# A change to a kernel

A Trainium2 kernel in raw Bass. Each change is traced through the code before it is run; then its result is given, and at the end why.

## The inputs

From the reference program:

~~~python
D_MODEL = 1024
BATCH = 1
SEQ = 512
DEPTH = 2
MLA_HEADS = 4
QK_NOPE_DIM = 128
QK_ROPE_DIM = 64
QK_HEAD_DIM = QK_NOPE_DIM + QK_ROPE_DIM
V_HEAD_DIM = 128
Q_LORA_RANK = 256
KV_LORA_RANK = 128
ROPE_THETA = 10000.0
SB_HEADS = 4
SB_HEAD_DIM = 128
D_FF = 2816
CONV_WIDTH = 3
BLOCK_Q = 128
SUB = 16
N_SUB = BLOCK_Q // SUB
EPS = 1e-6
N_MOD = 6
MLA_WIDTH = MLA_HEADS * V_HEAD_DIM
SB_WIDTH = SB_HEADS * SB_HEAD_DIM
IN_SPLITS = (Q_LORA_RANK, KV_LORA_RANK, QK_ROPE_DIM, SB_WIDTH, SB_WIDTH, SB_WIDTH, D_MODEL, D_MODEL)
D_IN = sum(IN_SPLITS)
IN_SPLIT_POINTS = [sum(IN_SPLITS[:i + 1]) for i in range(len(IN_SPLITS) - 1)]
CTX_LEN = 256
GRID_W = 64
N_MIXERS = 2
N_HEADS = 16
N_KV_HEADS = 4
HEAD_DIM = D_MODEL // N_HEADS
KV_GROUP = N_HEADS // N_KV_HEADS
ROPE_PAIRS_PER_AXIS = HEAD_DIM // 4
Q_BLOCK = 128
CONV_WIDTH_2 = 31
CONV_PAD = CONV_WIDTH_2 // 2
D_FF_2 = (((8 * D_MODEL + 2) // 3 + 255) // 256) * 256
N_CONV_LAYERS = (DEPTH + N_MIXERS - 1) // N_MIXERS
def setup_inputs(seed=0):
    out = dict(first_inputs(seed))
    for name, value in second_inputs(seed + 1).items():
        if name != "x":
            out[name + "_2"] = value
    return out
def setup_inputs(seed=0):
    import zlib
    import numpy as np
    out = dict(_drawn_inputs(seed))
    spreads = {}
    factors = {'g_norm1': 8.0,
     'b_in': 6.863,
     'g_q_lat': 8.0,
     'g_kv_lat': 8.0,
     'g_q_head': 8.0,
     'g_k_head': 8.0,
     'g_norm2': 6.708,
     'b_conv': 6.88,
     'conv_b_pw1_2': 64.0,
     'conv_b_dw_2': 200.0,
     'conv_ln_g_2': 23.632,
     'conv_ln_b_2': 64.0,
     'conv_b_pw2_2': 64.0,
     'attn_q_g_2': 64.0,
     'attn_k_g_2': 64.0,
     'ctx_2': 4.085,
     'c_ctx_2': 4.177,
     'b_mod_2': 8.0,
     'norm_g_2': 6.834,
     'conv_w_pw1_2': 2.775,
     'conv_w_dw_2': 2.767,
     'attn_wq_2': 2.731,
     'attn_wk_2': 2.722}
    for name, (base, spread) in spreads.items():
        noise = np.random.default_rng([zlib.crc32(name.encode()), seed]).standard_normal(out[name].shape)
        drawn = base * np.exp(spread * noise) if base else spread * noise
        out[name] = __import__('jax').numpy.asarray(drawn.astype(out[name].dtype))
    for name, factor in factors.items():
        out[name] = (out[name] * factor).astype(out[name].dtype)
    return out
~~~

## The kernel

This version passes the check below. Parts that the changes do not touch are left out, as marked.

~~~python
import math
import numpy as np
import concourse.bass as bass
from concourse import mybir
ALU = mybir.AluOpType
ACT = mybir.ActivationFunctionType
AX = mybir.AxisListType
F32 = mybir.dt.float32
F32R = mybir.dt.float32r
I32 = mybir.dt.int32
P = 128
EPS = 1e-6
# ... lines 13 to 18 left out
        self.at = {}
# ... lines 20 to 25 left out
    def mark(self, name, *event, by=1):
        self.raised[name] = self.raised.get(name, 0) + by
        assert (name, event) not in self.at, (name, event)
        self.at[name, event] = self.raised[name]
        return self.sems[name], by
    def ready(self, name, *event):
        if self.known is None:
            return self.sems[name], self.at.get((name, event), 1)
        return self.sems[name], self.known[name, event]
def constants(theta, rope_half, seq, grid_w, pairs):
    i = np.arange(P)
    cols, at = [], {}
    def put(name, a):
        at[name] = (sum(c.shape[1] for c in cols), a.shape[1])
# ... lines 40 to 60 left out
def write(nc, a, out, tally):
    mark, ready = tally.mark, tally.ready
    _, SEQ, D = a["x"].shape
    CTX = a["ctx_2"].shape[1]
    DEPTH = a["w_in"].shape[0]
    KD = D // P
# ... lines 67 to 72 left out
    QT = SEQ // P
    KVH, HD = 4, 64
# ... lines 75 to 78 left out
    CUTS = np.cumsum([0, 256, 128, 64, 512, 512, 512, D, D]).tolist()
    C_QL, C_KV, C_KR, C_Q, C_K, C_V, C_GM, C_GS, _ = CUTS
# ... lines 81 to 92 left out
    def vector(name, src, n, dup=False):
# ... lines 94 to 139 left out
    RAW, WS, TM = 3, 3, 3
    raw = [sb(f"raw{i}", [8 * P]) for i in range(RAW)]
    Wh = [sb(f"Wh{i}", [8 * P], F32R) for i in range(WS)]
    Wl = [sb(f"Wl{i}", [8 * P], F32R) for i in range(WS)]
    SV, SY, ST, SR = (sb(n, [SEQ]) for n in ("stat_v", "stat_y", "stat_t", "stat_r"))
# ... lines 145 to 150 left out
    v_ctx = sb("v_ctx", [CTX // P, KVH * HD])
# ... lines 152 to 159 left out
    def at(name, kb, shape, dt=F32):
# ... lines 161 to 202 left out
    PE_FIRST = TAPS - 4 * QUADS
# ... lines 204 to 217 left out
    KT = (SEQ + CTX) // P
    q_parts = at("q_parts", 0, [2 * KD, SEQ], F32R)
    k_hi, k_lo = at("k_hi", 32, [KVH, SEQ + CTX], F32R), at("k_lo", 44, [KVH, SEQ + CTX], F32R)
    v_parts = at("v_parts", 56, [KT, KVH, 3, HD], F32R)
# ... lines 222 to 242 left out
    for row, n, src, dup in vec_rows:
# ... lines 244 to 253 left out
    for n in (["bank_full%d" % b for b in range(8)] + ["bank_free%d" % b for b in range(8)]
              + ["raw_in%d" % r for r in range(RAW)]
# ... lines 256 to 259 left out
    slabs, split_no, release = [], {}, {}
    def full(job):
        return ready("bank_full%d" % bank_of[job], *job)
    def free(job):
        return tally.sems["bank_free%d" % bank_of[job]], use_of[job]
# ... lines 265 to 268 left out
    def bank(job, n=SEQ):
# ... lines 270 to 278 left out
    attention_jobs = ([("k2", "x", p) for p in range(KVH // 2)] + [("v2", "x", i) for i in range(2)]
                      + [("q2", "x", j) for j in range(KD)])
    CTX_HEADS = KVH // 2 + 2
# ... lines 282 to 285 left out
        return tag[1][-1] if tag[0] == "post" else "c" if tag[-1] == "c" else "x"
    def h_of(tag):
        if tag[-1] != "c":
            return Hh, Hl
        return HC[0 if tag[0:2] == ("n", 1) else 56]
# ... lines 291 to 300 stand in the diff
    block = block_cm.__enter__()
    NS = {"x": SEQ, "c": CTX}
    SUMMED = ([("n2", l) for l in range(DEPTH)] + [("n1", 1), ("n", 0, "x"), ("n", 0, "c"), ("post", ("att", "x")), ("post", ("ffn", 1, "x"))]
              + [("post", (*y, x)) for y in (("conv",), ("ffn", 0)) for x in "xc"])
    BY_TOKEN = [t for t in SUMMED if t != ("post", ("ffn", 1, "x"))]
    @block.tensor
    def _(pe):
        def begin(job, ring="work"):
            if ring in ("work", "pair"):
                size = 2 if ring == "pair" else 1
                b = turn_of["work"]
                b += b % size
                b %= 6
                turn_of["work"] = (b + size) % 6
            else:
                b, size = {"stat": 6, "mod": 7}[ring], 1
            begin_at(job, b, size)
        def begin_at(job, b, size):
            bank_of[job] = b
            use_of[job] = uses[b] = uses.get(b, 0) + 1
            for x in range(b, b + size):
                if holder.get(x):
                    pe.wait_ge(*free(holder[x]))
                holder[x] = job
        def slab(key, src, k, w, kind="split"):
            slabs.append((key, src if isinstance(src, list) else [(0, w, src)], k, w, kind))
            split_no[key] = len(split_no)
            pe.wait_ge(*low_ready(key))
            i = split_no[key] % WS
            w *= 2 if kind == "twice" else 1
            return (Wh[i][:, 0:k * w].rearrange("p (k c) -> p k c", k=k),
                    Wl[i][:, 0:k * w].rearrange("p (k c) -> p k c", k=k))
# ... lines 333 to 338 left out
        def gemm(job, w, xh, xl, n, cols=slice(0, P), start=True, stop=True, each=None):
# ... lines 340 to 353 left out
        def both(job, w, i, cols, x, c, first, last, streams="xc"):
# ... lines 355 to 359 left out
        def linear_both(job, src, c_tag, kind="split"):
# ... lines 361 to 431 left out
        def stat(job, parts, n, matrix="ones"):
# ... lines 433 to 577 left out
        def last_turns(j):
            tag = ("post", ("ffn", 1, "x"))
            job, ev = ("ss", tag), (tag, j)
            if j == 0:
                pe.wait_ge(*ready("x_new", ("att", "x"), KD - 1))
# ... lines 583 to 587 left out
            if j > 0:
                pe.wait_ge(*ready("y_gained", j - 1))
                to_tokens(("yt", j - 1), sl[(j - 1) % 2][:, :])
            if j == KD - 1:
# ... lines 592 to 599 left out
                pe.wait_ge(*ready("y_gained", j))
# ... lines 601 to 640 left out
        def down(name, w_src, half, n, stat_tag, after=None):
# ... lines 642 to 669 left out
        def conv_both():
            for j in range(KD):
                w = {x: a["conv_w_pw1_2"][0, :, c0 + j * P:c0 + (j + 1) * P] for x, c0 in (("a", 0), ("g", D))}
                if j == 0:
                    third = a["conv_w_pw1_2"][0, :, P:2 * P]
                    linear_trio_both(("n", 0, "x"), *((("pw1" + x, "x", j), w[x], "split") for x in "ag"),
                                     (("pw1a", "x", 1), third, "split"))
# ... lines 677 to 680 left out
            for c in range(KD):
                if c == KD - 1:
                    quad_taps(c)
                for s, ring in (("x", "stat"), ("c", "mod")):
                    if c == 0:
                        begin(("mean", s), ring)
                    pe.wait_ge(*free(("taps", c)))
                    at_s = slice(0, SEQ) if s == "x" else slice(C_AT, SPAN)
# ... lines 689 to 695 left out
            linear_pair_both(("ln", "x"), *((("pw2", "x", j), pw2(j), "split") for j in range(2)))
# ... lines 697 to 702 left out
        def quad_taps(j):
            job = ("taps", j)
            begin(job, "pair")
            pe.wait_ge(*ready("shifted", j, 3, 3))
            pe.wait_ge(*ready("tap_weights", j))
            b, first = bank_of[job], (pe_from(j) - PE_FIRST) // 4
            for at_s, o in ((slice(0, SEQ), PS[:, b, :]), (slice(C_AT, SPAN), PS[:, b + 1, PAD:PAD + CTX])):
                for q in range(first, QUADS):
                    lag = 4 * (q - first)
                    for g in range(4):
                        mm = pe.matmul(o[32 * g:32 * g + 32, :], WQ[j % 2][:, q, g, :],
                                       UQ[:, g, at_s.start + lag:at_s.stop + lag], start=q == first, stop=q == QUADS - 1,
# ... lines 715 to 718 left out
                norm_stat(tag, c, n)
        def attention_inputs():
            tag, c_tag = ("n", 1, "x"), ("n", 1, "c")
            wk = lambda p: a["attn_wk_2"][0, :, p * P:(p + 1) * P]
# ... lines 723 to 729 stand in the diff
                        linear_both(job, a["attn_wv_2"][0, :, g * P:(g + 1) * P], c_tag)
                    else:
                        linear(job, job, a["attn_wq_2"][0, :, g * P:(g + 1) * P], SEQ)
                one = jobs[i - 1]
                if one[0] == "v2":
# ... lines 735 to 748 stand in the diff
            stat(("ss", "k2", "c", g), [(("k2", "c", g), 0, P, True, True)], CTX, "blocks")
        def values_turned(job, n):
            begin(("turned", *job))
            pe.wait_ge(*free(("v2", "x", job[-1]) if job[0] == "v2" else job))
            for t in range(n // P):
                c = slice(t * P, (t + 1) * P)
                src = (vt[job[-1] % 2] if job[0] == "v" else head_in(job) if job[1] == "x" else vt_c[job[-1]])
                mm = pe.transpose(bank(("turned", *job))[:, c], src[:, c], const("ident"))
            mm.then_inc(*fill(("turned", *job)))
        def latents(l):
            w_in, tag = a["w_in"][l], ("n1", l)
            linear_pair(tag, SEQ, (("kv", l), w_in[:, C_KV:C_KR], "split"), (("kr", l), w_in[:, C_KR:C_Q], "twice"))
# ... lines 761 to 768 left out
        def up_latents(l):
# ... lines 770 to 772 left out
            for h in range(HEADS):
                job = ("kn", l, h)
                begin(job)
                c = slice(2 * h * P, (2 * h + 1) * P)
                three(bank(job), w[0][:, 0, c], w[1][:, 0, c], kv_h[:, :], kv_l[:, :], True, True).then_inc(*fill(job))
            wv = [x[:, 0, :].rearrange("p (h two c) -> p h two c", h=HEADS, two=2)[:, :, 1, :] for x in w]
            for t in range(QT):
                job, tile = ("vm", l, t), slice(t * P, (t + 1) * P)
                begin(job)
# ... lines 782 to 788 left out
            for pair in range(2):
# ... lines 790 to 796 left out
                for h in range(2):
                    job = ("qn", l, 2 * pair + h)
                    begin(job)
                    gemm(job, w, ql_h, ql_l, SEQ, slice(h * P, (h + 1) * P)).then_inc(*fill(job))
                job = ("qr", l, pair)
                begin(job)
                gemm(job, w, ql_h, ql_l, SEQ, slice(2 * P, 3 * P)).then_inc(*fill(job))
# ... lines 804 to 839 left out
        def stick_breaking(l):
# ... lines 841 to 852 left out
            def y(h):
# ... lines 854 to 856 left out
                if h == 0:
                    pe.wait_ge(*free(("turned", "v", l, HEADS - 1)))
# ... lines 859 to 912 left out
        def merge(l):
            w_in, tag = a["w_in"][l], ("n1", l)
            for p in range(KD // 2):
# ... lines 916 to 918 left out
                for b, w_src, yh, yl in (("bm", "w_branch_mla", yml_h, yml_l), ("bs", "w_branch_sb", ysb_h, ysb_l)):
# ... lines 920 to 923 left out
                    for i in range(2):
                        job = (b, l, 2 * p + i)
                        begin(job)
                        gemm(job, w, yh, yl, SEQ, slice(i * P, (i + 1) * P)).then_inc(*fill(job))
                    release[key] = full(job)
                    mods()
        def ffn_1(l):
            tag = ("n2", l)
            for half in range(2):
                for f in range(half * FH, (half + 1) * FH):
                    w = [a["w_up"][l][:, (s * FC + f) * P:(s * FC + f + 1) * P] for s in range(2)]
                    if f == 0:
                        linear_pair(tag, SEQ, *((("up", l, s, f), w[s], "split") for s in range(2)))
# ... lines 937 to 939 left out
                down(("dn", 1, l, "x"), a["w_down"][l], half, SEQ,
                     ("n1", l + 1) if l + 1 < DEPTH else ("n", 0, "x"))
                if l == 1 and half == 0:
                    mods_at["load c"] = len(slabs)
                    load_x("c")
        def gqa_attend():
            tiles = [(h, i) for h in range(G_HEADS) for i in range(QT)]
            def scores(n, h, i):
# ... lines 948 to 956 stand in the diff
                    mm = pe.matmul(PS[:, b + 1, 0:CTX], q, k[:, g, SEQ:], start=k is k_hi, stop=k is k_lo,
                                   skip_group_check=True)
                mm.then_inc(*fill(job))
            def turn(n, h, i):
                job, rest = ("pt2", h, i), ("pt2_ctx", n // 2)
                begin_at(job, 4 + n % 2, 1)
                pe.wait_ge(*ready("p2_scaled", h, i))
                for kb in range(QT):
                    c = slice(kb * P, (kb + 1) * P)
                    mm = pe.transpose(bank(job)[:, c], p2[n % 5][:, c], const("ident"))
                mm.then_inc(*fill(job))
                if n % 2 == 1:
                    begin_at(rest, 6, 1)
# ... lines 970 to 974 left out
            def pv(u):
                h, half = u // 2, u % 2
                job, g = ("y2", h), h * KVH // G_HEADS
                if half == 0:
                    begin(job, "mod")
# ... lines 980 to 982 left out
                for kb in range(KT):
                    v = v_parts[:, kb, g, h % 2:h % 2 + 2, :].rearrange("p b d -> p (b d)")
                    pe.matmul(o, v, pt2_hi[u % 2][:, kb, :], start=kb == 0, stop=False, skip_group_check=True)
                    mm = pe.matmul(o, v, pt2_lo[u % 2][:, kb, :], start=False, stop=kb == KT - 1, skip_group_check=True)
                mm.then_inc(*(fill(job) if half == 1 else mark("pt2_used", u)))
# ... lines 988 to 993 stand in the diff
                    turn(n - 4, *tiles[n - 4])
            for j in range(KD):
                job = ("wo2", j)
                begin(job)
                w = slab(job, k_p(a["attn_wo_2"][0, :, j * P:(j + 1) * P]), KD, P)
                parts = lambda i: ready("y2_low", i)
# ... lines 1000 to 1005 left out
        def vec_columns(tiles, event):
            pe.wait_ge(*ready(event))
            for v0 in range(tiles[0], tiles[-1] + 1, 4):
                job = ("vec", v0)
                begin(job)
# ... lines 1011 to 1029 left out
        for l in range(DEPTH):
# ... lines 1031 to 1036 left out
            for j in range(KD):
                job = ("wo", l, j)
                begin(job)
# ... lines 1040 to 1073 left out
    def halves(slab, src, dst):
        _, _, k, w, kind = slab
        if kind != "twice":
            return src[:, 0:k * w], dst[:, 0:k * w]
        return (src[:, 0:k * w].rearrange("p (k c) -> p k c", k=k).unsqueeze(2).broadcast_to([P, k, 2, w]),
                dst[:, 0:2 * k * w].rearrange("p (k e c) -> p k e c", k=k, e=2))
    @block.vector
    def _(dve):
# ... lines 1082 to 1087 left out
        sr, newton = {"x": None, "c": None}, {"x": None, "c": None}
        tmp_free, tmp_n = {}, {"one": 0, "both": 0}
        def after(inst, name, *event):
            inst.then_inc(*mark(name, *event))
            return tally.sems[name], tally.at[name, event]
        def own(inst):
            chain_n[0] += 1
            return after(inst, "dve_chain", chain_n[0])
        def ahead(key):
            for k, i in slabs_ahead(key, done):
                mod_work(done[0])
                if by_pool(k):
                    continue
                src, high = halves(slab_of[k], raw[number[k] % RAW], Wh[i])
                _, low = halves(slab_of[k], raw[number[k] % RAW], Wl[i])
                dve.wait_ge(*ready("w_high", k))
                dve.tensor_tensor(low, src, high.bitcast(F32), ALU.subtract).then_inc(*mark("w_low", k))
        def mod_work(slab_n):
            while mod_events and mod_events[0][2] <= slab_n:
                what, block_of, _, r = mod_events.pop(0)
# ... lines 1108 to 1111 left out
        def mod_sum(block_of, r):
# ... lines 1113 to 1119 left out
            else:
                dve.wait_ge(*ready("mod_sum", block_of, r - 1))
                one = dve.scalar_tensor_tensor(acc, mod_w[:, :], c, acc, ALU.mult, ALU.add)
# ... lines 1123 to 1150 left out
        def rstd(job, n, count):
            s = stream(job)
            tag, by_token = job[1], job[1] in BY_TOKEN
            v, y, t, r = (TOKENS if by_token else STATS)[s]
            n = n // P if by_token else n
            sums_over[job] = count, newton[s]
            dve.wait_ge(*ready("stat_ln", job))
            if newton[s]:
                dve.wait_ge(*newton[s])
            dve.tensor_scalar(v[:, 0:n], bank(job, n), 1.0 / count, EPS, ALU.mult, ALU.add).then_inc(*empty(job))
            dve.wait_ge(*free(job))
            dve.wait_ge(*ready("stat_y", job))
            done_ = own(dve.tensor_tensor(t[:, 0:n], y[:, 0:n], y[:, 0:n], ALU.mult))
            dve.wait_ge(*done_)
            done_ = own(dve.scalar_tensor_tensor(t[:, 0:n], v[:, 0:n], -0.5, t[:, 0:n], ALU.mult, ALU.mult))
            dve.wait_ge(*done_)
            if sr[s] and not by_token:
                dve.wait_ge(*sr[s])
            root_ = dve.scalar_tensor_tensor(r[:, 0:n], t[:, 0:n], 1.5, y[:, 0:n], ALU.add, ALU.mult)
            done_ = after(root_, "stat_r", tag) if by_token else own(root_)
            dve.wait_ge(*done_)
            newton[s] = done_
# ... lines 1173 to 1183 left out
        def norm_to_h(tag, n, g, sh, gains=None, ring="one", rooted=False):
            s = stream(("ss", tag))
            high, lo = h_of(tag)
# ... lines 1187 to 1193 left out
            def low(c):
# ... lines 1195 to 1232 left out
        def post_norm(tag, n, src, gg, ring="one"):
# ... lines 1234 to 1258 left out
        def conv_both():
# ... lines 1260 to 1312 left out
            for s in ("x", "c"):
                tag, n, slot = ("ln", s), NS[s], {}
                high, lo = h_of(tag)
# ... lines 1316 to 1390 left out
        def last_norm():
            job = ("ss", ("post", ("ffn", 1, "x")))
# ... lines 1393 to 1399 left out
            done_ = own(dve.tensor_tensor(t, y, y, ALU.mult))
            dve.wait_ge(*done_)
            done_ = own(dve.scalar_tensor_tensor(t, v, -0.5, t, ALU.mult, ALU.mult))
            dve.wait_ge(*done_)
            done_ = own(dve.scalar_tensor_tensor(r, t, 1.5, y, ALU.add, ALU.mult))
# ... lines 1405 to 1407 left out
            for i in range(QT):
                dve.scalar_tensor_tensor(XT[:, i, :], YT[:, i, :], r[:, i:i + 1], XT[:, i, :], ALU.mult, ALU.add)\
                   .then_inc(*mark("out_rows", i))
        def copy_tokens(job, n):
            dst = v_sb if job[0] == "v" else v_ctx
            job, c = ("turned", *job), job[-1]
# ... lines 1414 to 1416 left out
        def rope(job, buf, n):
            dve.wait_ge(*full(job))
            i, o = tmp(("rope", job))
            dve.tensor_tensor(o[:, 0:n], bank(job, n), turnS[:, 0:n], ALU.mult).then_inc(*empty(job))
            t = own(dve.tensor_tensor(buf, buf, turnC[:, 0:n], ALU.mult))
            dve.wait_ge(*t)
            dve.wait_ge(*free(job))
            tmp_free[i] = after(dve.tensor_tensor(buf, buf, o[:, 0:n], ALU.add), "rotated", job)
            return tmp_free[i]
        def attention_inputs():
            norms_to_h("n", 1, "one")
# ... lines 1428 to 1450 stand in the diff
            one = v_parts[:, 0:QT, 2 * c:2 * c + 2, :, :]
            dve.tensor_tensor(one[:, :, :, 1, :], bank(("turned", *job), n).rearrange("p (t g d) -> p t g d", t=QT, g=2),
                              one[:, :, :, 0, :].bitcast(F32), ALU.subtract)
            i = dve.tensor_copy(one[:, :, :, 2, :], one[:, :, :, 0, :].bitcast(F32))
            i.then_inc(*empty(("turned", *job)))
        def low_parts(job):
            name, _, g = job
            src = head_in(job)
            dve.wait_ge(*ready("high_parts", job))
            if name == "k2":
                for e in range(2):
                    at_e = slice(e * HD, (e + 1) * HD)
                    for d in range(2):
                        i = dve.tensor_tensor(k_lo[d * HD:(d + 1) * HD, 2 * g + e, 0:SEQ], src[at_e, :],
                                              k_hi[at_e, 2 * g + e, 0:SEQ].bitcast(F32), ALU.subtract)
            else:
                for e in range(2):
                    at_h, at_l = slice(e * HD, (e + 1) * HD), slice((1 - e) * HD, (2 - e) * HD)
                    i = dve.tensor_tensor(q_parts[at_l, 2 * g + e, :], src[at_h, :],
                                          q_parts[at_h, 2 * g + e, :].bitcast(F32), ALU.subtract)
            i.then_inc(*mark("low_parts", job))
        def head_norm(job, n):
            x = k_ctx[:, job[-1], :]
            rstd(("ss", *job), n, HD)
            sr["x"] = after(scaled(x, x, vec("k_g"), n), "head_scaled", *job)
# ... lines 1476 to 1483 left out
        def half_angles():
            dve.wait_ge(*ready("sines"))
            t = own(dve.tensor_tensor(turnC[:, :], turnC[:, :], turnC[:, :], ALU.mult))
            dve.wait_ge(*t)
            own(dve.tensor_scalar(turnC[:, :], turnC[:, :], -2.0, 1.0, ALU.mult, ALU.add))
            t = own(dve.tensor_scalar(turnS[:, :], turnS[:, :], const("sign_half"), None, ALU.mult))
            dve.wait_ge(*t)
        own(dve.memset(PS[:, 7, :], 0.0))
# ... lines 1492 to 1494 left out
        t = own(dve.tensor_copy(angle[:, :], pos_i[:, :]))
# ... lines 1496 to 1526 left out
        def minus_abs(l, h):
# ... lines 1528 to 1530 left out
            dve.wait_ge(*own(dve.tensor_tensor(z, z, mask("mask_kq"), ALU.add)))
# ... lines 1532 to 1544 left out
        for l in range(DEPTH):
# ... lines 1546 to 1590 left out
            def weights_of(h):
                for i, (lo, n) in enumerate(((0, 512), (off[1], 512), (off[2], 256))):
# ... lines 1593 to 1595 left out
                    dve.tensor_tensor(z, z, bank(job, n), ALU.subtract).then_inc(*empty(job))
# ... lines 1597 to 1622 left out
            for n in range(len(tiles) + 4):
                if n < len(tiles):
# ... lines 1625 to 1629 left out
                    dve.wait_ge(*own(dve.tensor_tensor(d, d, mask("mask_qk"), ALU.add)))
# ... lines 1631 to 1647 left out
            def merged_low(j):
# ... lines 1649 to 1682 left out
            for half in range(2):
                for f in range(half * FH, (half + 1) * FH):
                    ups = [("up", l, s, f) for s in range(2)]
                    tok = [None, None]
                    for tap in (1, 0):
                        for s in range(2):
# ... lines 1689 to 1698 left out
                            if tap == 1:
                                tok[s] = own(ins)
# ... lines 1701 to 1728 left out
        for n in range(len(tiles) + 10):
            if n < len(tiles):
                job = ("s2", *tiles[n])
                dve.wait_ge(*full(job))
# ... lines 1733 to 1738 stand in the diff
                dve.wait_ge(*ready("y2_other", h))
                if h >= 2:
                    dve.wait_ge(*ready("y2_low", h // 2 - 1))
                dve.tensor_tensor(y2_out[rows, :], bank(("y2", h))[rows, :], ST[rows, :], ALU.add).then_inc(*empty(("y2", h)))
            if 0 <= n - 1 < len(tiles):
                dve.wait_ge(*free(("s2", *tiles[n - 1])))
                if n - 1 >= 5:
                    dve.wait_ge(*ready("p2_scaled", *tiles[n - 6]))
                dve.reciprocal(ri2[(n - 1) % 5], rs2[(n - 1) % 5]).then_inc(*mark("sum_inverse", n - 1))
            if 0 <= n - 5 < len(tiles):
                job, u = ("pt2", *tiles[n - 5]), (n - 5) // 2
                cols = slice((n - 5) % 2 * P, ((n - 5) % 2 + 1) * P)
                dve.wait_ge(*ready("pt2_high", n - 5))
                dve.tensor_tensor(pt2_lo[u % 2][:, 0:QT, cols], bank(job).rearrange("p (k c) -> p k c", c=P),
                                  pt2_hi[u % 2][:, 0:QT, cols].bitcast(F32), ALU.subtract).then_inc(*empty(job))
                if n % 2 == 0:
                    dve.wait_ge(*ready("pt2_high", "ctx", u))
                    dve.tensor_tensor(pt2_lo[u % 2][:, QT:, :], bank(("pt2_ctx", u)).rearrange("p (k c) -> p k c", k=KT - QT),
                                      pt2_hi[u % 2][:, QT:, :].bitcast(F32), ALU.subtract).then_inc(*empty(("pt2_ctx", u)))
            if n >= 17 and n % 8 == 1:
                j = (n - 17) // 8
                dve.wait_ge(*ready("y2_high", j))
                dve.tensor_tensor(y2_l[:, j, :], y2_out[:, :], y2_h[:, j, :].bitcast(F32), ALU.subtract)\
                   .then_inc(*mark("y2_low", j))
        for j in range(KD):
            ahead(("wo2", j))
            sum_squares(("post", ("att", "x")), j - 1)
        rstd(("ss", ("post", ("att", "x"))), SEQ, D)
# ... lines 1767 to 1769 left out
    def _(act):
        keys = [s[0] for s in slabs]
        slab_of = {s[0]: s for s in slabs}
        number = {s[0]: i for i, s in enumerate(slabs)}
        done, chain_n, sq_n = [0], [0], [0]
        def own(inst):
            chain_n[0] += 1
            inst.then_inc(*mark("act_chain", chain_n[0]))
            return tally.sems["act_chain"], chain_n[0]
        def ahead(key):
            for k, i in slabs_ahead(key, done):
                n = number[k]
                src, high = halves(slab_of[k], raw[n % RAW], Wh[i])
                act.wait_ge(*ready("raw_in%d" % (n % RAW), k))
                if done[0] >= WS:
                    act.wait_ge(*release[keys[done[0] - WS]])
                act.activation(high, src, ACT.Copy).then_inc(*mark("w_high", k))
# ... lines 1787 to 1794 left out
        def evict(job, o, n, func=ACT.Copy, bias=None, scale=1.0):
# ... lines 1796 to 1800 left out
        def square(event, src, n, rows=slice(0, P), bias=0.0):
# ... lines 1802 to 1815 left out
        def root(job, n):
            count, newton = sums_over[job]
            by_token = job[1] in BY_TOKEN
            y = (TOKENS if by_token else STATS)[stream(job)][1]
            n = n // P if by_token else n
            ln_and_exp()
            act.wait_ge(*full(job))
            if newton:
                act.wait_ge(*newton)
            act.activation(y[:, 0:n], bank(job, n), ACT.Ln, scale=1.0 / count, bias=const("eps"))\
               .then_inc(*mark("stat_ln", job))
            act.wait_ge(*ready("stat_ln", job))
            act.activation(y[:, 0:n], y[:, 0:n], ACT.Exp, scale=-0.5).then_inc(*mark("stat_y", job))
# ... lines 1829 to 1856 left out
        def conv_both():
# ... lines 1858 to 1880 left out
            for s in ("x", "c"):
                for c in range(KD):
                    act.wait_ge(*ready("ln_pre", ("ln", s), c))
                    o = tb((("ln", s), c))[:, 0:NS[s]]
                    act.wait_ge(*own(silu(o, o, bias=vec("ln_b", c))))
# ... lines 1886 to 1898 left out
        def ffn_both():
            norms_to_h("f", 0, lambda c: ready("x_new", ("conv", "c"), c))
            for lo, hi in F_GROUPS:
                for f in range(lo, hi):
# ... lines 1903 to 1909 left out
                    if f == lo and lo > 0:
                        act.wait_ge(*full(("dn_both", F_GROUPS[F_GROUPS.index((lo, hi)) - 1][0], KD - 1)))
                    high_of(gb_h[:, f - lo, :], ("g", f), BOTH, "g_high", "both", f)
                for j in range(KD):
# ... lines 1914 to 1918 left out
                    elif hi == FC:
                        act.wait_ge(*free(job))
                        squares_of_y(("ffn", 0), j)
            for s in ("x", "c"):
                root(("ss", ("post", ("ffn", 0, s))), NS[s])
        def high_of(o, event, n, name, *e):
            act.activation(o, tb(event)[:, 0:n], ACT.Copy).then_inc(*mark(name, *e))
        def ffn_2(l, s):
            n, tag, name = NS[s], ("f", l, s), ("dn", 2, l, s)
            norm_to_h(tag, n, lambda c: col(2, l, s, 3, c))
            for half in range(2):
# ... lines 1930 to 1940 left out
                for j in range(KD):
# ... lines 1942 to 1946 left out
                    else:
                        evict(("xt", j), XT[:, :, j * P:(j + 1) * P], SEQ)
                        act.wait_ge(*free(job))
                        square((("post", ("ffn", l, s)), j), Y[:, j, 0:n], n)
                        if j >= 2:
                            act.wait_ge(*full(("yt", j - 2)))
                        act.activation(sl[j % 2][:, :], Y[:, j, :], ACT.Identity, scale=DER[2, l][:, 3 * KD + j, 0:1])\
                           .then_inc(*mark("y_gained", j))
            job, y = ("ss", ("post", ("ffn", 1, "x"))), small[:, QT:2 * QT]
            ln_and_exp()
            act.wait_ge(*full(job))
            act.activation(y, PS[:, bank_of[job], 0:QT], ACT.Ln, scale=1.0 / D, bias=const("eps")).then_inc(*mark("stat_ln", job))
            act.wait_ge(*ready("stat_ln", job))
            act.activation(y, y, ACT.Exp, scale=-0.5).then_inc(*mark("stat_y", job))
# ... lines 1961 to 1967 stand in the diff
                if i < len(jobs):
                    name, _, c = job = jobs[i]
                    ahead(job)
                    o = head_in(job)[:, :]
                    if i >= len(heads_in):
                        act.wait_ge(*head_in_free(jobs[i - len(heads_in)]))
                    if name != "q2":
                        act.wait_ge(*full(job))
                        act.activation(k_ctx[:, c, :] if name == "k2" else vt_c[c][:, :], bank(job, BOTH)[:, SEQ:], ACT.Copy)
                    if name == "v2":
                        evict(job, o, SEQ)
                    else:
                        act.wait_ge(*full(job))
                        square(job, bank(job), SEQ)
                        if name == "q2":
                            act.wait_ge(*ready("query_gain"))
                        evict(job, o, SEQ, ACT.Identity, None, vec("q_g" if name == "q2" else "k_g"))
                if 1 <= i <= len(jobs):
                    if jobs[i - 1][0] != "v2":
                        root(("ss", *jobs[i - 1]), SEQ)
                    else:
                        c = jobs[i - 1][-1]
                        turned = ("turned", *jobs[i - 1])
                        act.wait_ge(*full(turned))
                        act.activation(v_parts[:, 0:QT, 2 * c:2 * c + 2, 0, :],
                                       bank(turned).rearrange("p (t g d) -> p t g d", t=QT, g=2), ACT.Copy)\
                           .then_inc(*mark("v_high", c))
                if 0 <= g < KVH // 2:
                    root(("ss", "k2", "c", g), CTX)
                if i >= 2 and jobs[i - 2][0] != "v2":
                    high_parts(jobs[i - 2])
        def high_parts(job):
            name, _, g = job
            src = head_in(job)
            act.wait_ge(*ready("head_scaled", *job))
            if name == "k2":
                for e in range(2):
                    for d in range(2):
                        i = act.activation(k_hi[d * HD:(d + 1) * HD, 2 * g + e, 0:SEQ], src[e * HD:(e + 1) * HD, :], ACT.Copy)
            else:
                for e in range(2):
                    i = act.activation(q_parts[e * HD:(e + 1) * HD, 2 * g + e, :], src[e * HD:(e + 1) * HD, :], ACT.Copy)
            i.then_inc(*mark("high_parts", job))
        for i, (o, src) in enumerate(pieces[0]):
# ... lines 2012 to 2024 left out
        for l in range(DEPTH):
# ... lines 2026 to 2064 left out
            def log_part(h):
# ... lines 2066 to 2068 left out
                act.wait_ge(*own(act.activation(o, o, ACT.Exp)))
# ... lines 2070 to 2077 left out
            for i in range(2 * HEADS):
# ... lines 2079 to 2087 left out
                else:
# ... lines 2089 to 2091 left out
                    if h >= 2:
                        act.wait_ge(*full(("turned", "v", l, h - 2)))
# ... lines 2094 to 2152 left out
            name = ("dn", 1, l, "x")
# ... lines 2154 to 2185 left out
        squares_of_x(("f", 0, "x"), SEQ, lambda c: ready("x_new", ("conv", "x"), c))
        ffn_both()
        squares_of_x(("n", 1, "x"), SEQ, lambda c: ready("x_new", ("ffn", 0, "x"), c))
        attention_inputs()
        tiles = [(h, i) for h in range(G_HEADS) for i in range(QT)]
        for n in range(len(tiles) + 9):
# ... lines 2192 to 2202 stand in the diff
                act.wait_ge(*full(job))
                if n % 2 == 0 and u >= 2:
                    act.wait_ge(*(full(("y2", (u - 2) // 2)) if u % 2 == 1 else ready("pt2_used", u - 2)))
                act.activation(pt2_hi[u % 2][:, 0:QT, cols], bank(job).rearrange("p (k c) -> p k c", c=P), ACT.Copy)\
                   .then_inc(*mark("pt2_high", n - 4))
                if n % 2 == 1:
                    act.wait_ge(*full(("pt2_ctx", u)))
                    act.activation(pt2_hi[u % 2][:, QT:, :], bank(("pt2_ctx", u)).rearrange("p (k c) -> p k c", k=KT - QT),
                                   ACT.Copy).then_inc(*mark("pt2_high", "ctx", u))
            if 10 <= n < len(tiles) + 7 and n % QT == 2:
                h = (n - 10) // QT
                rows, other = (slice(e * HD, (e + 1) * HD) for e in (h % 2, 1 - h % 2))
# ... lines 2215 to 2217 left out
                act.activation(ST[rows, :], bank(("y2", h))[other, :], ACT.Copy).then_inc(*mark("y2_other", h))
            if n >= 16 and n % 8 == 0:
                j = (n - 16) // 8
                act.wait_ge(*free(("y2", 2 * j + 1)))
                act.activation(y2_h[:, j, :], y2_out[:, :], ACT.Copy).then_inc(*mark("y2_high", j))
        for j in range(KD):
            ahead(("wo2", j))
            act.wait_ge(*full(("wo2", j)))
            square((("post", ("att", "x")), j), bank(("wo2", j)), SEQ)
            evict(("wo2", j), Y2[:, j, :], SEQ)
        root(("ss", ("post", ("att", "x"))), SEQ)
        squares_of_x(("f", 1, "x"), SEQ, lambda c: ready("x_new", ("att", "x"), c))
        ffn_2(1, "x")
    @block.gpsimd
    def _(pool):
        for i, (o, src) in enumerate(pieces[1]):
            pool.dma_start(o, src).then_inc(*mark("vec_in_rest", *([i] if i + 1 < len(pieces[1]) else []), by=16))
        for d, one in enumerate(slabs):
            if not by_pool(one[0]):
                break
            src, high = halves(one, raw[d % RAW], Wh[d % WS])
            _, low = halves(one, raw[d % RAW], Wl[d % WS])
            pool.wait_ge(*ready("w_high", one[0]))
            pool.tensor_tensor(low, src, high.bitcast(F32), ALU.subtract).then_inc(*mark("w_low_pool", one[0]))
        w_dw = vec("w_dw", 0, TAPS * KD).rearrange("p (t j) -> p t j", j=KD)
        pool.wait_ge(*ready("w_low_pool", slabs[d - 1][0]))
# ... lines 2244 to 2249 left out
        pool.wait_ge(*full(("dn", 1, DEPTH - 1, "x", 1, KD - 1)))
# ... lines 2251 to 2254 left out
                pool.wait_ge(*full(("taps", j - 2)))
            w = tap_cols[:, :, :, j].rearrange("p g q -> p q g").unsqueeze(3).broadcast_to([P, QUADS, 4, 32])
            fold = const("fold").unsqueeze(1).unsqueeze(1).broadcast_to([P, QUADS, 4, 32])
            pool.tensor_tensor(WQ[j % 2][:, :, :, :], fold, w, ALU.mult).then_inc(*mark("tap_weights", j))
# ... lines 2259 to 2268 stand in the diff
                pool.wait_ge(*own(pool.tensor_copy(k_hi[d * HD:(d + 1) * HD, e::2, SEQ:], src), "k", e, d))
# ... lines 2270 to 2283 stand in the diff
            pool.tensor_scalar(p2[n % 5][:, :], p2[n % 5][:, :], ri2[n % 5], None, ALU.mult)\
                .then_inc(*mark("p2_scaled", h, i))
    @block.sync
    def _(sp):
# ... lines 2288 to 2296 left out
        for i, (o, src) in enumerate(loads):
# ... lines 2298 to 2300 left out
        def load_slab(n, src, k, w, key):
            o = raw[n % RAW][:, 0:k * w].rearrange("p (k c) -> p k c", k=k)
            for lo, hi, piece in src:
                last = [] if hi == w else [lo]
                sp.dma_start(o[:, :, lo:hi], piece).then_inc(*mark("raw_in%d" % (n % RAW), key, *last, by=16))
        for r in range(KD):
            if r == KD - 1:
                for n, (key, src, k, w, _) in enumerate(slabs[0:2]):
# ... lines 2309 to 2321 left out
        number = {s[0]: i for i, s in enumerate(slabs)}
        before = None
        for n, (key, src, k, w, kind) in enumerate(slabs):
            while mod_units and n >= (before[2] + 5 if before else 4):
                block_of, r, _ = unit = mod_units.pop(0)
                if before:
                    if before[0] in MOD_ACC:
                        sp.wait_ge(*ready("mod_sum", *before[0:2]))
                    elif before[1] == KD - 1:
# ... lines 2331 to 2348 left out
            if n >= RAW:
                sp.wait_ge(*low_ready(slabs[n - RAW][0]))
            if n >= 2:
                load_slab(n, src, k, w, key)
        for t in range(QT):
            sp.wait_ge(*ready("out_rows", t))
            sp.dma_start(out[0, t * P:(t + 1) * P, :], XT[:, t, :]).then_inc(*mark("stored", t, by=16))
        sp.wait_ge(*ready("stored", QT - 1))
    block_cm.__exit__(None, None, None)
BLOCK_1_SLABS = set("kv kr ql q ukv uq k v gm gs bm bs wo up".split())
SIGNALS = """const_in vec_in vec_in_rest mod_w_in mod_w_used mod_sum c_in pos_in x_in turn_in c_act angle sines
w_high w_low w_low_pool w_used squares squares_used sums stat_ln stat_y h_pre h_high h_low x_new pads
# ... lines 2361 to 2367 stand in the diff
         "attn_wq_2 attn_wk_2 attn_wv_2 attn_wo_2 attn_q_g_2 attn_k_g_2 ffn_w1_2 ffn_w3_2 ffn_w2_2").split()
def kernel(**inputs):
    import concourse.bacc as bacc
    from concourse.bass_utils import run_bass_kernel_spmd
    arrays = {n: np.ascontiguousarray(inputs[n]) for n in NAMES}
    known = None
    for _ in range(2):
# ... lines 2375 to 2383 left out
~~~

## The check

Each version is built for the chip and then run in the instruction-level simulator with its race detector on. The run must end, and the outputs must be finite and agree with the reference within bounds. A version can fail by a data race, a semaphore race, a deadlock, NaN or inf, wrong values, a read of memory that it has not written, or a refusal by the build. The simulator fills memory that was never written with NaN and refuses most reads of bytes that still belong to an earlier tile.

## Change 1, to the kernel above

~~~diff
--- before.py
+++ after.py
@@ -291,10 +291,14 @@
     def head_in(job):
         return heads_in[attention_jobs.index(job) % len(heads_in)]
     def head_in_free(job):
-        return full(("turned", *job)) if job[0] == "v2" else ready("low_parts", job)
+        return full(("turned", *job)) if job[0] == "v2" else low_parts_ready(job)
+    POOL_SLABS = [("q2", "x", j) for j in range(KD)] + [("wo2", 0), ("wo2", 1)]
+    LAST_TWO = attention_jobs[-2:]
+    def low_parts_ready(job):
+        return ready("low_parts" if job[0] == "k2" or job in LAST_TWO else "low_parts_pool", job)
     WARM = 8
     def by_pool(key):
-        return key[0] in BLOCK_1_SLABS or key[0:2] == ("dn", 1)
+        return key[0] in BLOCK_1_SLABS or key[0:2] == ("dn", 1) or key in POOL_SLABS
     def low_ready(key):
         return ready("w_low_pool" if by_pool(key) else "w_low", key)
     block_cm = nc.Block()
@@ -723,7 +727,7 @@
             linear_pair_both(tag, *((("k2", "x", p), wk(p), "split") for p in range(2)))
             jobs = attention_jobs
             head_stat(jobs[0])
-            for i in range(2, len(jobs) + 1):
+            for i in range(2, len(jobs)):
                 if i < len(jobs):
                     name, _, g = job = jobs[i]
                     if name == "v2":
@@ -735,14 +739,17 @@
                     values_turned(one, SEQ)
                     values_turned(("v2", "c", one[-1]), CTX)
                 else:
-                    head_stat(one)
+                    head_stat(one, 4 if one in LAST_TWO else None)
                 if 0 <= i - CTX_HEADS < KVH // 2:
                     ctx_key_stat(i - CTX_HEADS)
-        def head_stat(one):
+        def head_stat(one, swap_bank=None):
             name, _, g = one
             job = ("swap2", name, g)
             stat(("ss", *one), [(one, 0, P, True, True)], SEQ, "blocks")
-            begin(job)
+            if swap_bank:
+                begin_at(job, swap_bank, 1)
+            else:
+                begin(job)
             pe.wait_ge(*free(one))
             pe.matmul(bank(job), const("swap_pair"), head_in(one)[:, :], start=True, stop=True).then_inc(*fill(job))
         def ctx_key_stat(g):
@@ -948,9 +955,9 @@
                 job, g = ("s2", h, i), h * KVH // G_HEADS
                 begin_at(job, 2 * (n % 2), 2)
                 if (h, i) == (0, 0):
-                    pe.wait_ge(*ready("ctx_parts"))
+                    pe.wait_ge(*ready("ctx_parts", "k_low"))
                 if h % 2 == 0 and i == 0:
-                    pe.wait_ge(*ready("low_parts", ("q2", "x", h // 2)))
+                    pe.wait_ge(*low_parts_ready(("q2", "x", h // 2)))
                 q, b = q_parts[:, h, i * P:(i + 1) * P], bank_of[job]
                 for k in (k_hi, k_lo):
                     pe.matmul(PS[:, b, :], q, k[:, g, 0:SEQ], start=k is k_hi, stop=k is k_lo, skip_group_check=True)
@@ -988,6 +995,8 @@
             for n in range(len(tiles) + 7):
                 if n < len(tiles):
                     scores(n, *tiles[n])
+                if n == 1:
+                    head_stat(LAST_TWO[1], 5)
                 if n >= 8 and n % 2 == 0:
                     pv((n - 8) // 2)
                 if 0 <= n - 4 < len(tiles):
@@ -1428,23 +1437,24 @@
             dve.tensor_scalar(vec("q_g"), vec("q_g"), -float(HD) ** -0.5, None, ALU.mult).then_inc(*mark("query_gain"))
             dve.wait_ge(*ready("turn_in"))
             jobs = attention_jobs
-            for i in range(len(jobs) + 2):
-                if i < len(jobs):
-                    ahead(jobs[i])
-                if 1 <= i <= len(jobs):
+            for i in range(len(jobs)):
+                ahead(jobs[i])
+                if i >= 1:
                     if jobs[i - 1][0] == "v2":
                         values_low(jobs[i - 1], SEQ)
                         copy_tokens(("v2", "c", jobs[i - 1][-1]), CTX)
-                    else:
-                        name, _, g = jobs[i - 1]
-                        x = head_in(jobs[i - 1])[:, :]
-                        rope(("swap2", name, g), x, SEQ)
-                        rstd(("ss", *jobs[i - 1]), SEQ, HD)
-                        sr["x"] = after(dve.tensor_tensor(x, x, SR[:, :], ALU.mult), "head_scaled", *jobs[i - 1])
+                    elif jobs[i - 1] not in LAST_TWO:
+                        head_scale(jobs[i - 1])
                 if 0 <= i - CTX_HEADS < KVH // 2:
                     head_norm(("k2", "c", i - CTX_HEADS), CTX)
-                if i >= 2 and jobs[i - 2][0] != "v2":
+                if i >= 2 and jobs[i - 2][0] == "k2":
                     low_parts(jobs[i - 2])
+        def head_scale(job):
+            name, _, g = job
+            x = head_in(job)[:, :]
+            rope(("swap2", name, g), x, SEQ)
+            rstd(("ss", *job), SEQ, HD)
+            sr["x"] = after(dve.tensor_tensor(x, x, SR[:, :], ALU.mult), "head_scaled", *job)
         def values_low(job, n):
             c = job[-1]
             dve.wait_ge(*ready("v_high", c))
@@ -1733,6 +1743,10 @@
                 if n >= 3:
                     dve.wait_ge(*free(("s2", *tiles[n - 3])))
                 dve.tensor_reduce(nm[n % 3], banks2(job, SEQ + CTX), AX.X, ALU.min).then_inc(*mark("neg_max2", *tiles[n]))
+            if n < 2:
+                head_scale(LAST_TWO[n])
+            elif n in (2, 5):
+                low_parts(LAST_TWO[n // 4])
             if 11 <= n < len(tiles) + 8 and n % QT == 3:
                 h = (n - 11) // QT
                 rows = slice(h % 2 * HD, (h % 2 + 1) * HD)
@@ -1961,7 +1975,7 @@
         def attention_inputs():
             norms_to_h("n", 1, lambda c: ready("x_new", ("ffn", 0, "c"), c))
             jobs = attention_jobs
-            for i in range(len(jobs) + 2):
+            for i in range(len(jobs)):
                 g = i - CTX_HEADS
                 if 0 <= g < KVH // 2:
                     square(("k2", "c", g), k_ctx[:, g, :], CTX)
@@ -2192,11 +2206,19 @@
             if n < len(tiles):
                 job = ("s2", *tiles[n])
                 act.wait_ge(*ready("neg_max2", *tiles[n]))
+                if n == 2:
+                    act.wait_ge(*low_parts_ready(attention_jobs[-3]))
                 if n >= 5:
                     act.wait_ge(*full(("pt2_ctx", (n - 5) // 2)))
                     act.wait_ge(*ready("sum_inverse", n - 5))
                 act.activation(p2[n % 5][:, :], banks2(job, SEQ + CTX), ACT.Exp, bias=nm[n % 3], scale=-1.0,
                                accum_out=rs2[n % 5]).then_inc(*empty(job))
+            if n == 0:
+                high_parts(LAST_TWO[0])
+            if n == 1:
+                root(("ss", *LAST_TWO[1]), SEQ)
+            if n == 2:
+                high_parts(LAST_TWO[1])
             if 0 <= n - 4 < len(tiles):
                 job, u = ("pt2", *tiles[n - 4]), (n - 4) // 2
                 cols = slice(n % 2 * P, (n % 2 + 1) * P)
@@ -2259,10 +2281,14 @@
         def own(inst, *event):
             inst.then_inc(*mark("ctx_parts", *event))
             return ready("ctx_parts", *event)
-        pool.wait_ge(*ready("x_new", ("ffn", 0, "x"), KD - 1))
-        pool.wait_ge(*ready("head_scaled", "k2", "c", KVH // 2 - 1))
-        pool.wait_ge(*free(("turned", "v2", "c", 1)))
-        for e in range(2):
+        def slab_low(key):
+            d = [one[0] for one in slabs].index(key)
+            src, high = halves(slabs[d], raw[d % RAW], Wh[d % WS])
+            _, low = halves(slabs[d], raw[d % RAW], Wl[d % WS])
+            pool.wait_ge(*ready("w_high", key))
+            pool.tensor_tensor(low, src, high.bitcast(F32), ALU.subtract).then_inc(*mark("w_low_pool", key))
+            pool.wait_ge(*ready("w_low_pool", key))
+        def context_keys(e):
             at_e = slice(e * HD, (e + 1) * HD)
             src = k_ctx[at_e, 0:KVH // 2, :]
             for d in range(2):
@@ -2270,14 +2296,38 @@
             for d in range(2):
                 low = pool.tensor_tensor(k_lo[d * HD:(d + 1) * HD, e::2, SEQ:], src, k_hi[at_e, e::2, SEQ:].bitcast(F32),
                                          ALU.subtract)
-                pool.wait_ge(*own(low, "k_low", e, d))
-        for c in range(2):
-            v = v_ctx[:, :, c * P:(c + 1) * P].rearrange("p t (g d) -> p t g d", g=2)
-            one = v_parts[:, QT:, 2 * c:2 * c + 2, :, :]
-            for b in (0, 2):
-                pool.wait_ge(*own(pool.tensor_copy(one[:, :, :, b, :], v), "v", c, b))
-            i = pool.tensor_tensor(one[:, :, :, 1, :], v, one[:, :, :, 0, :].bitcast(F32), ALU.subtract)
-        own(i)
+                pool.wait_ge(*own(low, "k_low", *((e, d) if (e, d) != (1, 1) else ())))
+        def context_values():
+            for c in range(2):
+                v = v_ctx[:, :, c * P:(c + 1) * P].rearrange("p t (g d) -> p t g d", g=2)
+                one = v_parts[:, QT:, 2 * c:2 * c + 2, :, :]
+                for b in (0, 2):
+                    pool.wait_ge(*own(pool.tensor_copy(one[:, :, :, b, :], v), "v", c, b))
+                i = pool.tensor_tensor(one[:, :, :, 1, :], v, one[:, :, :, 0, :].bitcast(F32), ALU.subtract)
+                pool.wait_ge(*own(i, "v_low", c))
+        def query_low(job):
+            pool.wait_ge(*ready("high_parts", job))
+            for e in range(2):
+                at_h, at_l = slice(e * HD, (e + 1) * HD), slice((1 - e) * HD, (2 - e) * HD)
+                i = pool.tensor_tensor(q_parts[at_l, 2 * job[-1] + e, :], head_in(job)[at_h, :],
+                                       q_parts[at_h, 2 * job[-1] + e, :].bitcast(F32), ALU.subtract)
+                i.then_inc(*mark("low_parts_pool", job, *([] if e else [0])))
+                pool.wait_ge(*ready("low_parts_pool", job, *([] if e else [0])))
+        pool.wait_ge(*ready("x_new", ("ffn", 0, "x"), KD - 1))
+        first = len(attention_jobs) - KD
+        for key in POOL_SLABS[0:2]:
+            slab_low(key)
+        for i in range(first, len(attention_jobs)):
+            slab_low(POOL_SLABS[i - first + 2])
+            if i == first:
+                pool.wait_ge(*free(("turned", "v2", "c", 1)))
+                context_values()
+            if i == first + 2:
+                pool.wait_ge(*ready("head_scaled", "k2", "c", KVH // 2 - 1))
+            if i - first in (2, 3):
+                context_keys(i - first - 2)
+            if i >= first + 2:
+                query_low(attention_jobs[i - 2])
         for n in range(G_HEADS * QT):
             h, i = divmod(n, QT)
             pool.wait_ge(*ready("sum_inverse", n))
@@ -2361,7 +2411,7 @@
 shifted tap_weights tap_cols centred ln_pre stat_r
 g_high g_low hidden gate conv_last rotated kr_scaled qr_scaled kv_scaled kv_high kv_low ql_scaled ql_high
 ql_low minus_abs log_part log_terms stick_w ysb_high neg_max p_scaled pt_used ym_high merged merged_high
-merged_low head_scaled high_parts low_parts ctx_parts v_high pt2_high neg_max2 p2_scaled sum_inverse pt2_used query_gain y2_high y2_other y2_low y_gained out_rows stored dve_chain act_chain""".split()
+merged_low head_scaled high_parts low_parts low_parts_pool ctx_parts v_high pt2_high neg_max2 p2_scaled sum_inverse pt2_used query_gain y2_high y2_other y2_low y_gained out_rows stored dve_chain act_chain""".split()
 NAMES = ("x c positions w_ada b_ada g_norm1 w_in b_in g_q_lat w_uq g_kv_lat w_ukv g_q_head g_k_head w_branch_mla "
          "w_branch_sb w_out g_norm2 w_up w_conv b_conv w_down c_2 ctx_2 c_ctx_2 w_mod_2 b_mod_2 norm_g_2 "
          "conv_w_pw1_2 conv_b_pw1_2 conv_w_dw_2 conv_b_dw_2 conv_ln_g_2 conv_ln_b_2 conv_w_pw2_2 conv_b_pw2_2 "
~~~

### Trace

1. The diff, hunk by hunk.
- Helpers: `POOL_SLABS` (q2 0..7, wo2 0..1), `LAST_TWO` (q2 6, q2 7), `low_parts_ready`; `by_pool` widened.
- PE inputs: the loop stops at i = 11; `head_stat` may take a fixed swap bank (4, later 5).
- PE scores: waits become `ctx_parts`/`k_low` and `low_parts_ready`; `head_stat(LAST_TWO[1], 5)` goes in at n = 1.
- DVE inputs: 12 trips; `head_scale` split out; only k2 keeps `low_parts` there. DVE attend: `head_scale` at n = 0, 1; `low_parts` at n = 2, 5.
- ACT: 12 trips; attend gains `high_parts` at n = 0 and 2, a `root` at n = 1, a wait for q2 5 at n = 2.
- Pool: slab low parts, context values, context keys and q2 0..5 low parts interleaved; semaphore `low_parts_pool`.

2. Coverage. With KVH = 4 and KD = 8, `attention_jobs` has 12 entries: k2 0-1, v2 2-3, q2 at 4-11. Pool runs i = 4..11 with `first` = 4: `query_low(attention_jobs[i - 2])` at i = 6..11 covers indices 4..9, that is q2 0..5. DVE does q2 6 at n = 2 (2//4 = 0) and q2 7 at n = 5 (5//4 = 1). ACT does high parts for indices 0..9 in its loop and 10, 11 in attend. Every q2 has one writer of each half.

3. Slabs. Pool does q2 0 and q2 1 first, then `POOL_SLABS[i - first + 2]`: q2 2 at i = 4 through q2 7 at i = 9, wo2 0 at 10, wo2 1 at 11. That is all ten, in slab order. `low_ready` sends PE and SP to `w_low_pool`, and DVE's `ahead` hits `if by_pool(k): continue`. The starting Pool loop breaks at the first non-pool slab, the convolution's, so these late ones are not taken twice.

4. Reuse of `Wl`. Could Pool overwrite a slot PE still reads? It waits `w_high` of the key, and ACT issued that after `act.wait_ge(*release[keys[done[0] - WS]])`. The raw slot is reloaded only after `low_ready(slabs[n - RAW][0])`. Both orders hold.

5. Does Pool's order block? At i = 6 it needs `w_high` for slab index 8, and at i = 11 for wo2 1, before `query_low` of q2 5. ACT at n = 2 waits for that q2 5. So ACT must convert wo2 1 by its trip 11. `slabs_ahead` is left out. Three weight slots allow a lookahead of two: at trip 11, `ahead` would convert wo2 1 after waiting for the gemm of q2 6, which PE does at i = 10. The two slabs taken before Pool's loop match that lookahead. With it, index 8 is converted at ACT trip 6, before ACT's later waits on Pool. No printed line shows a cycle; a shorter lookahead would make one.

6. Head buffer reuse. At trip i ACT waits for the low part of `jobs[i - len(heads_in)]`; the length is left out. Trying three: trip 7 waits for q2 0, done at Pool i = 6 after slab index 8 (ACT trip 6), `head_scaled` of k2 c 1 (DVE trip 5) and `high_parts` of q2 0 (end of ACT trip 6). Trip 11 waits for q2 4, done at Pool i = 10 after wo2 0 (ACT trip 10). All these precede.

7. Semaphore events. `query_low` marks `(job, 0)` then `(job,)` and waits after each; `low_parts_ready` asks for `(job,)`. Context marks are `v`, `v_low`, `k`, `k_low`; the last, for (1, 1), is the bare `k_low`, which PE awaits. Pool waits after every increment of `ctx_parts` and `low_parts_pool`, and `k_low` follows the values too. `pv` is therefore still covered without the removed final `own(i)`. A Pool read of partitions another core wrote needs a completion wait, as the Trainium skill's GPSIMD Engine Reference states; here `high_parts` comes from ACT, and the keys' copy is waited on before the subtract.

8. Removed order: PE formerly waited `low_parts` for q2 0 on the counter that also covered k2 0 and 1. Now q2 0 is on another counter. Can PE read `k_lo[..., 0:SEQ]` early? DVE subtracts k2 1 at trip 3; `head_scaled` of q2 0 is raised at DVE trip 5, after waits on its own chain. ACT's `high_parts` waits for that, Pool for ACT, PE for Pool. The Trainium skill's PSUM page calls the VectorE queue strict FIFO. ACT also waits `low_parts` of k2 1 when it reuses that head buffer, at trip 4 if there are three. The chain reaches PE.

9. Earlier context values. Pool used to wait first for `head_scaled` of k2 c 1. Values now run at i = 4 after `free(("turned", "v2", "c", 1))`, which is DVE's copy into `v_ctx`. The destination `v_parts` is 18 KiB at 56, where an older context `HC` lived; the turned v2 values come after both normalisations and follow `x_new` of the FFN. The keys still wait for `head_scaled`.

10. PSUM. Swap q2 6 takes bank 4 at PE i = 11; `begin_at` waits for its holder. If that is q2 7 itself, ACT's trip 11 evicts it without needing the swap. scores(0) uses banks 0-1, scores(1) 2-3, then at n = 1 the stat and swap of q2 7 (explicit bank 5). The prior stat holder is q2 6, freed by `rstd` at DVE n = 0, which needs ACT's `root` at trip 11. turn(0) at PE n = 4 waits for bank 4's rope; turn(1) waits for bank 5's. All freed by DVE n = 1.

11. Cycle among attend engines. DVE n = 0: reduce tile 0, scale q2 6. ACT n = 0: exp, then high parts. PE n = 1: scores(1), stat and swap. DVE n = 1: reduce tile 1 first, then rope, then waits `stat_ln`. ACT n = 1: waits `neg_max2` of tile 1, already raised, then `root`. DVE finishes, then raises `sum_inverse` 0. ACT n = 2 finds `head_scaled` of q2 7. DVE n = 5 finds its `high_parts`. No circle. The last consumers are h = 12 and 14, tiles 48 and 56, after those low parts.

12. Shared statistics. `ST` is rstd's scratch for x and ACT's `y2_other` target from n = 10; ACT passed `head_scaled` of q2 7 at n = 2, so that order holds. `newton` is recorded in DVE's order q2 5, 6, 7 and ACT's roots keep it.

13. Overlays. `p2`, `heads_in`, the squares and rope's temporary have their addresses left out, and q2 6 and q2 7 now live into attend. ACT's wait for q2 5 at n = 2 suggests that `p2[2]` shares bytes with a head buffer. Low parts of q2 6 precede `neg_max2` 3 on DVE; those of q2 7 come only at n = 5, after `p2[3]` and `p2[4]` may be written. Whether those overlap cannot be settled.

14. Weighing. No printed line gives a fault. The riskiest new access is the PE read of k2's low keys without a direct wait, closed by `act.wait_ge(*ready("head_scaled", *job))` ahead of Pool's wait. The remaining risks are a race through a hidden overlay, then a deadlock through a short `slabs_ahead`. The forecast is a pass.

Verdict before the run: it passes the check (chance of passing: 72 in 100).

### Result

The version passed the check. It also gave the right result on a Trainium2 chip.

## Why change 1 passed

A near version failed with a data race:

~~~text
RaceCondition: Serialization hazard (Pool instruction with Q7 core 4 reading SBUF partitions 64-79 then Pool instruction with Q7 core 0 reading SBUF partitions 64-79): the earlier instruction is Pool instruction #342 and engine Pool is only synchronized with Pool instructions through #341 when the current instruction issues; two Q7 cores both reading, or both writing, the same 16 SBUF partitions at the same time can corrupt data and hang the Pool engine (seen on trn2 hardware). Make the Pool engine wait for the earlier instruction's completion before it issues the current one.
Earlier instruction:
[cut]
~~~

From that version to this one:

~~~diff
--- before.py
+++ after.py
@@ -2288,4 +2288,5 @@
             pool.wait_ge(*ready("w_high", key))
             pool.tensor_tensor(low, src, high.bitcast(F32), ALU.subtract).then_inc(*mark("w_low_pool", key))
+            pool.wait_ge(*ready("w_low_pool", key))
         def context_keys(e):
             at_e = slice(e * HD, (e + 1) * HD)
~~~

It holds because each Pool instruction that changes the start partition comes after a completion wait. The weak place is `slab_low`, now interleaved with half-partition work. Its subtract starts at partition 0 and spans all 128, so core 4 reads 64-79. `context_keys(1)` reads `k_ctx[at_e, ...]` from partition 64, where the cores are counted from the operand's start, so core 0 reads 64-79.

The near version differs only by lacking `pool.wait_ge(*ready("w_low_pool", key))` at the end of `slab_low`. Its message names core 4 and then core 0 on 64-79, with Pool synchronised only through #341, one short of #342. The pair is likely the q2 5 slab subtract at i = 7 and the first copy of `context_keys(1)`: the trip before ended on `query_low`'s own wait, and in the near version Pool does not wait for that slab before the copy.

The deciding rule comes from the message: two Q7 cores reading, or writing, the same 16 partitions need a completion wait between them. The skill's GPSIMD page states only the stale-read case.

In the earlier kernel the slab loop was followed by `pool.wait_ge(*ready("w_low_pool", slabs[d - 1][0]))`, and slabs never alternated with context keys. This version passed the simulator and also gave the right result on the chip.

The trace in hindsight. The outcome was right, but the deciding risk was only grazed. Step 7 ("Pool waits after every increment") touches the saving habit, yet it applies it to counter order and to reads of partitions another core wrote. It never considers two cores reading the same partitions, and no step quotes the wait in `slab_low`. Step 14 names another access as the riskiest.

Step 5 rests on the left-out `slabs_ahead`, step 6 on a guessed three head buffers, step 10 on an unseen bank holder, and step 13 on left-out addresses. The pass settles the doubts of steps 5 and 13: no deadlock and no reported overlay race in this build. It does not confirm the guessed lookahead or buffer count.

To carry over. When a change interleaves full-partition Pool instructions with ones whose operands start at partition 64, check for a completion wait between each neighbouring pair, even where both only read the shared partitions.
